# A change to a kernel

A Trainium2 kernel in raw Bass. Each change is traced through the code before it is run; then its result is given, and at the end why.

## The inputs

From the reference program:

~~~python
D_MODEL = 1024
BATCH = 1
SEQ = 256
DEPTH = 2
N_A = DEPTH // 2
N_B = DEPTH - N_A
LRU_WIDTH = D_MODEL
LRU_HEADS = 8
LRU_BLOCK = LRU_WIDTH // LRU_HEADS
LRU_CONV = 4
LRU_C = 8.0
N_HEADS = 8
HEAD_DIM = D_MODEL // N_HEADS
Q_BLOCK = 128
D_FF = 3 * D_MODEL
FFN_CONV = 3
DN_ALPHA = (2 * DEPTH) ** 0.25
DN_BETA = (8 * DEPTH) ** -0.25
LN_EPS = 1e-5
GRID_W = 64
CTX_LEN = 256
A_GROUPS = 4
A_GROUP_DIM = 128
A_WIDTH = A_GROUPS * A_GROUP_DIM
B_WIDTH = 512
CONV_WIDTH = 31
CONV_PAD = (CONV_WIDTH - 1) // 2
AB_IN = A_WIDTH + 2 * B_WIDTH
AB_MIX = A_WIDTH + B_WIDTH
C_HEADS = 4
C_KV_HEADS = 2
C_GROUP = C_HEADS // C_KV_HEADS
C_HEAD_DIM = 128
C_WIDTH = C_HEADS * C_HEAD_DIM
C_KV_WIDTH = C_KV_HEADS * C_HEAD_DIM
D_HEADS = 4
D_NOPE = 128
D_ROPE = 64
D_V = 128
Q_LORA = 384
KV_LORA = 256
D_WIDTH = D_HEADS * D_V
CD_IN = C_WIDTH + 2 * C_KV_WIDTH + Q_LORA + KV_LORA + D_ROPE
CD_MIX = C_WIDTH + D_WIDTH
ROPE_THETA = 10000.0
N_GROUPS = 4
EXPERTS_PER_GROUP = 8
TOP_K = 2
def setup_inputs(seed=0):
    out = dict(first_inputs(seed))
    for name, value in second_inputs(seed + 1).items():
        if name != "x":
            out[name + "_2"] = value
    return out
def setup_inputs(seed=0):
    import zlib
    import numpy as np
    out = dict(_drawn_inputs(seed))
    spreads = {}
    factors = {'lru_b_in': 3.617,
     'lru_conv_b': 4.266,
     'lru_b_gates': 8.0,
     'lru_b_out': 6.014,
     'ffn_conv_b': 6.565,
     'ctx_2': 3.014,
     'norm_mix_g_2': 3.889,
     'conv_b_2': 7.22,
     'conv_norm_g_2': 5.1,
     'q_norm_g_2': 8.0,
     'k_norm_g_2': 8.0,
     'cq_norm_g_2': 8.0,
     'ckv_norm_g_2': 8.0,
     'router_grp_b_2': 8.0,
     'router_exp_b_2': 5.64}
    for name, (base, spread) in spreads.items():
        noise = np.random.default_rng([zlib.crc32(name.encode()), seed]).standard_normal(out[name].shape)
        drawn = base * np.exp(spread * noise) if base else spread * noise
        out[name] = __import__('jax').numpy.asarray(drawn.astype(out[name].dtype))
    for name, factor in factors.items():
        out[name] = (out[name] * factor).astype(out[name].dtype)
    return out
~~~

## The kernel

This version passes the check below. Parts that the changes do not touch are left out, as marked.

~~~python
from contextlib import ExitStack
import numpy as np
import concourse.bass as bass
from concourse import mybir
ALU = mybir.AluOpType
ACT = mybir.ActivationFunctionType
AX = mybir.AxisListType
F32 = mybir.dt.float32
BF16 = mybir.dt.bfloat16
I32 = mybir.dt.int32
ds = bass.ds
P = 128
D = 1024
KT = D // P
S = 256
# ... lines 16 to 22 left out
MSLOTS = 6
# ... lines 24 to 27 left out
NE = 32
B = 64
# ... lines 30 to 47 left out
TAB = {}
# ... lines 49 to 54 left out
    TAB[_name] = _at
    _at += _cols
NTAB = _at
# ... lines 58 to 84 left out
    put("iota", np.tile(p, (P, 1)).astype(np.float64))
# ... lines 86 to 109 left out
def build(nc, a):
    ctx = ExitStack()
    with ctx:
        def sb(name, shape, dt=F32):
            return ctx.enter_context(nc.sbuf_tensor(name, shape, dt))
        def sem(name):
            return ctx.enter_context(nc.semaphore(name))
# ... lines 117 to 119 left out
        X = sb("X", [P, KT, N2])
        H, S3 = (ring[:, MSLOTS + j, :].rearrange("p (k n) -> p k n", k=KT) for j in range(2))
        S1 = sb("S1", [P, KT, N2])
        S2 = sb("S2", [P, KT, N2])
        vec = sb("vec", [P, NVEC])
        tab = sb("tab", [P, NTAB])
# ... lines 126 to 130 left out
        rw = sb("rw", [P, 2, KT, 36])
        rb = sb("rb", [1, 2, 36])
        zb = sb("zb", [P, CH], BF16)
        rt = sb("rt", [P, 1024])
# ... lines 135 to 137 left out
        T = ctx.enter_context(nc.psum_tensor("T", [P, 8, 512], F32))
        def tabv(name, n, off=0, rows=P):
            return tab[0:rows, TAB[name] + off:TAB[name] + off + n]
        def vc(name, i=0, n=1):
            return vec[:, VEC[name] + i:VEC[name] + i + n]
        ident, ones = tabv("ident", P), tabv("ones", P)
        def flat(t):
            return t[:, :, :].rearrange("p a n -> p (a n)")
        def part(t, off, *dims):
            n = int(np.prod(dims))
            v = flat(t)[:, off:off + n]
            if len(dims) == 2:
                return v.rearrange("p (a b) -> p a b", a=dims[0])
            if len(dims) == 3:
                return v.rearrange("p (a b c) -> p a b c", a=dims[0], b=dims[1])
            return v
        x1 = X[:, :, 0:S]
        y_rows = nc.dram_tensor("y_rows", (max(NBLK) * B, D), F32, kind="Internal").ap()
# ... lines 156 to 184 left out
        add("out_cd", [cols(a["w_out_cd"], CH * i, CH) for i in range(2)], (0, 1))
        before_moe = [c0["in_cd"], len(chunks)]
        def slot(c, k=KT, n=CH):
            return ring[:, slot_of[c], 0:k * n].rearrange("p (k n) -> p k n", k=k)
        def mslot(s, k=KT, n=CH):
            return ring[:, s, 0:k * n].rearrange("p (k n) -> p k n", k=k)
        w_landed = sems("w_landed", SLOTS)
        full, free = sems("bank_full", 4), sems("bank_free", 4)
# ... lines 193 to 202 stand in the diff
            return T[:, u % 4, 0:n]
        def pair(u):
            return T[:, u % 4, :].rearrange("p (a n) -> p a n", a=2)
        def take(pe, u):
            if u >= 4:
                pe.wait_ge(free[u % 4], u // 4)
        def got(eng, u):
            eng.wait_ge(full[u % 4], u // 4 + 1)
        def read(eng, u):
            eng.wait_ge(free[u % 4], u // 4 + 1)
# ... lines 213 to 252 left out
        act_own, dve_own = sem("act_own"), sem("dve_own")
        s_out = sem("s_out")
        r = {k: sem(k) for k in (
            "ge", "gx", "m_ready", "dest", "planned", "zeroed", "m_full", "sg", "hm", "hT_full", "hT", "xT", "tr",
            "y_full", "m_act", "oh", "oh_own", "y_to", "y_all", "cb")}
# ... lines 258 to 265 left out
        def first_turn(eng, l):
            return 1 + eng.value_load(plan[0:1, 0, 0:1], min_val=NE // 2 - 1, max_val=NBLK[0] // 2 - 1) if l else 0
        def final_turn(eng, l, t0):
            return t0 + eng.value_load(plan[0:1, l, 0:1], min_val=NE // 2 - 1, max_val=NBLK[l] // 2 - 1)
        def turn_of_layer(i, t0, l):
            return i if l == 0 else nc.s_assert_within(i - t0, 0, NBLK[l] // 2 - 1, skip_runtime_bounds_check_because=
                                                       "the loop runs from t0 over at most that many turns")
        ybr, xp, xbr, gi, gr, av = (part(S1, 0, 8, S), part(S1, 2048, 8, S), part(S2, 0, 8, S),
                                    part(S2, 2048, 8, S), part(S3, 0, 8, S), part(S3, 2048, 8, S))
        m2, uu, hs = part(H, 0, 8, S), part(H, 2048, 8, S), part(S1, 2048, 8, S)
        hy, lo = part(S3, 0, 8, S), part(S2, 2048, 8, S)
        lns, lxc, lsq = part(H, 0, 8, S), part(S3, 2048, 8, S), part(S3, 0, 8, S)
        hab, gT = part(S1, 0, 2, 2, S), part(S1, 1024, 2, S)
        macc, mrow = part(S1, 1536, 2, 2, CH), part(S1, 3584, CH)
        kT, vv, qT, oT = part(S1, 0, 8, S), part(S1, 2048, 2, D), part(S2, 0, 8, S), part(S2, 2048, 8, S)
        zs, ze, zl, zw = part(S3, 0, 2, 512), part(S3, 1024, 2, 512), part(S3, 2048, 2, 512), part(S3, 3072, 2, 512)
# ... lines 282 to 288 stand in the diff
        qk, vC, cq = part(S1, 0, 4, 512), part(S1, 2048, 4, 256), part(S1, 3072, 3, S)
        ckv, kr, qn, qr = part(S2, 0, 2, 512), part(S2, 1024, 512), part(S2, 1536, 4, S), part(S2, 2560, 4, S)
        cdsq, cdr = part(S3, 0, 4, 512), part(H, 2048, 4, 512)
        kn, vD = part(S3, 0, 4, 512), part(S3, 2048, 4, 512)
        rtmp = part(H, 0, 4, 512)
        pp, pt, oo = part(H, 0, 2, 512), part(H, 1024, 2, 512), part(H, 2048, 8, S)
        def kt8(t, k, n=S):
            return t[:, k, 0:n]
        TT = [NTOK[l] // P for l in range(2)]
        nsq0 = [0, 4, 6, 10, 14, 18]
        ACT_F = ACT.Identity
        @block.sync
        def _(sp_):
            def released(c, i=0):
# ... lines 303 to 314 left out
                sp_.wait_ge(full[u % 4], u // 4 + 1)
# ... lines 316 to 347 left out
            def moe(l):
# ... lines 349 to 359 left out
                t0 = first_turn(sp_, l)
                for j, u in ((1, (u0["out_ab"] + 7, so_u["c", 15])[l]), (0, u0[f"rows{l}"] + 2 * TT[l] - 1)):
                    sp_.wait_ge(full[u % 4], u // 4 + 1)
# ... lines 363 to 392 left out
                sp_.wait_ge(r["m_full"], 2 * t0 + 3)
# ... lines 394 to 422 left out
        def _(pe):
            def landed(c):
                pe.wait_ge(w_landed[slot_of[c]], 16 * nth[c])
            def dense(c, n_tiles, rhs, u, width, k_tiles=KT, n=CH, m0=0, ready=None):
                w = slot(c, k_tiles, n)
                per = 512 // width
                for m in range(n_tiles):
# ... lines 430 to 437 left out
                    if m % per == per - 1 or m == n_tiles - 1:
                        ins.then_inc(full[(u + m // per) % 4], 1)
# ... lines 440 to 449 left out
            def keep_busy(n, bank_=5):
                for _ in range(n):
                    pe.matmul(T[:, bank_, :], zb[:, 0:P], zb[:, :], start=True, stop=True)
            def layer_norm(i):
# ... lines 454 to 466 left out
                if i % 2 == 0:
                    for b in range(4):
                        ins = pe.matmul(T[:, 4 + b, :], zb[:, 0:P], zb[:, :], start=True, stop=False,
                                        skip_group_check=True)
                    if i == 0:
                        ins.then_inc(g_used, 2)
                else:
                    keep_busy(6)
                pe.wait_ge(ln_rs, i + 1)
                spread(S, LN_STD).then_inc(ln_bc, 1)
                keep_busy(4, 1)
            def ffn(l):
                base = c0[f"ffn{l}"]
                with pe.Fori(0, NJ // 2) as i:
                    for p in range(2):
                        ca, cb, cd = (base + 5 * p + j for j in (0, 1, 4))
                        wa, wb, wd = slot(ca), slot(cb), slot(cd, MJ, D)
                        def up(m):
                            pe.wait_ge(f_conv, i * 8 + (4 * p + 24 * l + m + 1))
                            for h, w in ((0, wa), (1, wb)):
                                for k in range(KT):
                                    if p == 0 and m == 0 and h == 0:
                                        pe.wait_ge(x_ready, 16 * l + k + 1)
                                    ins = pe.matmul(T[:, m % 2, h * S:(h + 1) * S], w[:, k, m * P:(m + 1) * P],
                                                    x1[:, k, :], start=(k == 0), stop=(k == KT - 1))
                            ins.then_inc(f_full, 1)
                        def down(m):
                            pe.wait_ge(g_ready, i * 8 + (4 * p + 24 * l + m + 3))
                            for d in range(KT):
                                ins = pe.matmul(T[:, 4 + d // 2, (d % 2) * S:(d % 2 + 1) * S], wd[:, m, d * P:(d + 1) * P],
                                                gT[:, m % 2, :], start=False, stop=False, skip_group_check=True)
# ... lines 498 to 510 left out
                        for q in range(4):
                            ins = pe.matmul(T[32 * q:32 * q + 32, 2, :], ones[:, 0:32], macc[:, q // 2, q % 2, :],
# ... lines 513 to 516 left out
                        for m in range(4):
                            ins = pe.transpose(T[:, 3, m * P:(m + 1) * P], mrow[:, m * P:(m + 1) * P], ident)
                        ins.then_inc(mod_turned, 1)
            def norm_sums(r, k_tiles=KT, n=N2, sq=S1, off=0):
# ... lines 521 to 523 left out
                    ins = quarter_sums(sq[:, off + k, 0:n], n, k == 0, k == k_tiles - 1)
                ins.then_inc(n_ms, 1)
            def norm_spread(r, n=N2):
                pe.wait_ge(n_rs, r + 1)
                spread(n).then_inc(n_bc, 1)
            def norm(r, k_tiles=KT, n=N2, sq=S1, off=0):
                norm_sums(r, k_tiles, n, sq, off)
                keep_busy(6)
                norm_spread(r, n)
# ... lines 533 to 550 stand in the diff
                        u = u0[f"rows{l}"] + 2 * t + hf
                        take(pe, u)
                        for k in range(4):
                            ins = pe.transpose(bank(u)[:, k * P:(k + 1) * P],
                                               H[:, 4 * hf + k, t * P:(t + 1) * P], ident)
                        ins.then_inc(full[u % 4], 1)
                keep_busy(8)
                pe.wait_ge(r["m_ready"], l + 1)
# ... lines 559 to 568 stand in the diff
                for t in range(tt):
                    ins = pe.matmul(bank(u)[:, 0:NE], ones, m_[:, t, :], start=(t == 0), stop=(t == tt - 1))
                ins.then_inc(full[u % 4], 1)
            def experts(l):
                t0 = first_turn(pe, l)
                if l == 0:
                    pe.sem_inc(r["m_full"], 2)
                    pe.sem_inc(r["y_full"], 2)
                def turn_tokens(i):
                    pe.wait_ge(r["xT"], 2 * i + 1)
                    pe.wait_ge(r["oh"], i + 1)
                    for k in range(KT):
                        for t in range(TT[l]):
                            ins = pe.matmul(T[:, 6 + k // 4, (k % 4) * P:(k % 4 + 1) * P],
                                            hrow[:, t, k * P:(k + 1) * P], onehot[:, t, :],
                                            start=(t == 0), stop=(t == TT[l] - 1))
                    ins.then_inc(r["tr"], 1)
                def up(i, s, at, sems_, nth_):
                    for j in range(2):
                        pe.wait_ge(sems_[j], 16 * nth_)
                    pe.wait_ge(r["xT"], 2 * i + (s + 2))
                    w = ring[:, at:at + 2, :]
                    for k in range(KT):
                        for c in range(2):
                            ins = pe.matmul(T[c * B:(c + 1) * B, s, :].rearrange("p (g n) -> p g n", g=2),
                                            xgT[:, k, s * B:(s + 1) * B],
# ... lines 595 to 597 left out
                def turn_hidden(i, s):
                    pe.wait_ge(r["hm"], 2 * i + (s + 1))
                    for j in range(2):
                        ins = pe.transpose(T[:, 2, j * P:(j + 1) * P], hm[:, s, j * P:(j + 1) * P], ident)
                    ins.then_inc(r["hT_full"], 1)
                def down(i, s):
                    pe.wait_ge(r["landed"][3 * s + 2], 16 * i + 16)
                    pe.wait_ge(r["m_act"], 2 * i + (s + 1))
                    pe.wait_ge(r["hT"], 2 * i + (s + 1))
                    wd = mslot(3 * s + 2, MJ, D)
                    for f in range(MJ):
                        off = (f % 2) * P + (f // 2) * B
                        for n in range(2):
                            ins = pe.matmul(T[n * B:(n + 1) * B, 4 + s, :], hT[:, s, off:off + B],
                                            wd[:, f, n * 512:(n + 1) * 512], start=(f == 0), stop=(f == MJ - 1))
                    ins.then_inc(r["y_full"], 1)
# ... lines 614 to 620 stand in the diff
                pe.wait_ge(r["planned"], l + 1)
                ql = final_turn(pe, l, 0)
                tl = t0 + ql
                def turn(i, at, sems_, nth_):
                    turn_hidden(i, 0)
                    turn_tokens(i + 1)
                    up(i, 1, 3, second, i + 1)
                    down(i, 0)
# ... lines 629 to 631 left out
                with pe.Fori(0, PAIRS) as q:
                    turn(t0 + 2 * q, MSLOTS, odd, q + 1)
                    turn(t0 + 2 * q + 1, 0, even, q + 2)
                with pe.Fori(2 * PAIRS, ql) as q:
                    turn(t0 + q, 0, even, q - (PAIRS - 2))
# ... lines 637 to 641 left out
                keep_busy(80 - 20 * l, 1)
            def combine(l):
                tt = TT[l]
                pe.wait_ge(r["cb"], 4 + 2 * l)
                per = 4 // tt
                for k in range(KT):
                    u = u0[f"comb{l}"] + k // per
                    if k % per == 0:
                        take(pe, u)
                    for t in range(tt):
                        c = (k % per) * tt + t
                        ins = pe.transpose(bank(u)[:, c * P:(c + 1) * P],
                                           part(S1, 0, 4, D)[:, t, k * P:(k + 1) * P], ident)
                    if k % per == per - 1:
                        ins.then_inc(full[u % 4], 1)
# ... lines 657 to 667 left out
            for h in range(8):
                u = u0["gates"] + h
                take(pe, u)
# ... lines 671 to 674 left out
                ins.then_inc(full[u % 4], 1)
# ... lines 676 to 690 left out
            for j in range(2):
                c = c0["kv"] + 2 + j
                landed(c)
                for t in range(2):
# ... lines 695 to 699 left out
                    ins.then_inc(full[u % 4], 1)
# ... lines 701 to 706 left out
            for what, h in att_order:
# ... lines 708 to 725 left out
                ins.then_inc(full[u % 4], 1)
# ... lines 727 to 747 left out
            for g in range(4):
                for st in range(2):
# ... lines 750 to 754 left out
                    ins.then_inc(full[u % 4], 1)
            for g in range(4):
# ... lines 757 to 765 left out
                ins.then_inc(full[u % 4], 1)
# ... lines 767 to 785 left out
            for m in range(4):
                out_ab(m, range(4, 8)).then_inc(full[(u + m) % 4], 1)
            for m in range(4, 8):
                take(pe, u + m)
                out_ab(m, range(8)).then_inc(full[(u + m) % 4], 1)
# ... lines 791 to 800 left out
            for t in range(4):
# ... lines 802 to 806 left out
                if t % 2 == 1:
                    ins.then_inc(full[(u + 4 + t // 2) % 4], 1)
# ... lines 809 to 817 left out
            ins.then_inc(full[(u + 10) % 4], 1)
# ... lines 819 to 823 left out
            ins.then_inc(full[u % 4], 1)
# ... lines 825 to 827 left out
            ins.then_inc(full[(u + 1) % 4], 1)
            pe.wait_ge(cd_sq, 2)
            for j in range(4):
                take(pe, u + 2 + j)
                pe.matmul(bank(u + 2 + j), ones, cdsq[:, j, :], start=True, stop=True)\
                    .then_inc(full[(u + 2 + j) % 4], 1)
# ... lines 834 to 837 left out
            for h in range(4):
# ... lines 839 to 843 left out
                if h % 2 == 1:
                    ins.then_inc(full[(u + h // 2) % 4], 1)
            for h in range(4):
# ... lines 847 to 851 left out
                if h % 2 == 1:
                    ins.then_inc(full[(u + 2 + h // 2) % 4], 1)
# ... lines 854 to 857 left out
            for h in range(4):
# ... lines 859 to 862 left out
                ins.then_inc(full[(u + h) % 4], 1)
            for t in range(4):
# ... lines 865 to 870 left out
                ins.then_inc(full[(u + 4 + t) % 4], 1)
            u = u0["rope_c"]
            pe.wait_ge(cd_qk, 1)
            for j in range(3):
# ... lines 875 to 877 left out
                pe.matmul(out, tabv("swap", P), rhs, start=True, stop=True).then_inc(full[(u + j) % 4], 1)
            u = u0["rope_d"]
            read(pe, u0["uq"] + 3)
            for j in range(3):
                take(pe, u + j)
                rhs = part(S2, 2560 + 512 * j, 512)[0:64, :] if j < 2 else kr[0:64, 0:S]
                pe.matmul(bank(u + j, 512 if j < 2 else S)[0:64, :], tabv("swap", 64, rows=64), rhs,
                          start=True, stop=True).then_inc(full[(u + j) % 4], 1)
# ... lines 886 to 888 left out
            for what, n in so_order:
# ... lines 890 to 903 left out
                else:
                    read(pe, so_u["b", n])
                    for k in range(4):
                        v = (vC[:, k, (h // 2) * P:(h // 2 + 1) * P] if h < 4 else
                             vD[:, k, (h - 4) * P:(h - 3) * P])
                        ins = pe.matmul(bank(u, P), v, pt[:, n % 2, k * P:(k + 1) * P],
                                        start=(k == 0), stop=(k == 3))
                ins.then_inc(full[u % 4], 1)
            read(pe, so_u["c", 15])
# ... lines 913 to 922 left out
        def _(act):
            own = Chain(act, act_own)
            A = nc.scalar.activation
            def layer_norm(i):
                nc.scalar.preload_act_table(ACT.Sqrt)
                for j in range(4):
                    act.wait_ge(ln_xc, 4 * i + j + 1)
                    A(lsq[:, 2 * j:2 * j + 2, :], lxc[:, 2 * j:2 * j + 2, :], ACT.Square).then_inc(ln_sq, 1)
                act.wait_ge(ln_var, i + 1)
                A(std[:, 0, 0:S // 4], T[:, LN_VAR, 0:S // 4], ACT.Sqrt, scale=1.0 / D, bias=LN_EPS).then_inc(ln_std, 1)
                for k in range(KT):
                    act.wait_ge(ln_nrm, 8 * i + k + 1)
                    A(x1[:, k, :], lns[:, k, :], ACT_F, bias=vc("ln_b", 8 * i + k)).then_inc(x_ready, 1)
            def ffn(l):
                nc.scalar.preload_act_table(ACT.Gelu_apprx_tanh)
                with act.Fori(0, NJ // 2) as i:
                    for t, m in ((t, t % 4) for t in range(8)):
                        for h in range(2):
# ... lines 941 to 945 left out
                            A(hab[:, m % 2, h, :], T[:, m % 2, h * S:(h + 1) * S], ACT_F,
# ... lines 947 to 949 left out
                        A(hab[:, m % 2, 0, :], hab[:, m % 2, 0, :], ACT.Gelu_apprx_tanh).then_inc(f_gelu, 1)
                        if m == 3:
                            act.wait_ge(mod_sum, i * 2 + (t // 4 + NJ * l + 1))
                            A(mrow, T[:, 2, :], ACT.Copy).then_inc(mod_row, 1)
            def norm(r, src, k_tiles=KT, n=N2, sq=S1, off=0, wait=None, shift=None, table=None):
                nc.scalar.preload_act_table(ACT.Sqrt)
                for j in range(k_tiles // 2):
                    if wait is not None:
                        wait(2 * j + 1)
                    A(sq[:, off + 2 * j:off + 2 * j + 2, 0:n], src[:, 2 * j:2 * j + 2, 0:n],
                      ACT.Square).then_inc(n_sq, 1)
                act.wait_ge(n_ms, r + 1)
                A(std[:, 0, 0:n // 4], T[:, 7, 0:n // 4], ACT.Sqrt, scale=1.0 / (k_tiles * P), bias=RMS_EPS).then_inc(n_std, 1)
                if table is not None:
                    nc.scalar.preload_act_table(table)
                if shift is not None:
                    l, w, q = shift
                    streams = n // S
                    for k in range(KT):
                        act.wait_ge(n_nrm, 8 * q + k + 1)
                        for v in range(streams):
                            ins = A(H[:, k, v * S:(v + 1) * S], H[:, k, v * S:(v + 1) * S], ACT_F,
                                    bias=modv[:, l, 24 * w + k, v:v + 1])
                        ins.then_inc(h_ready, 1)
            def evac(u, out, n=512, rows=P, in_=None, scale=1.0, func=ACT_F, bias=0.0):
                got(act, u)
                A(out, bank(u, n)[0:rows, :] if in_ is None else in_, func, scale=scale, bias=bias)\
# ... lines 977 to 990 stand in the diff
                t0 = first_turn(act, l)
                ql = final_turn(act, l, 0)
                tl = t0 + ql
                if l == 0:
                    for s in range(4):
                        act.sem_inc(r["y_st"][s], 32 * (2 * PAIRS + 1))
                    act.sem_inc(r["m_act"], 2)
                act.wait_ge(r["zeroed"], 16 * 4)
                def gate(i, s):
                    act.wait_ge(r["m_full"], 2 * i + (s + 3))
                    A(sg[:, s, :], T[:, s, 0:256], ACT.Silu).then_inc(r["sg"], 1)
                def hand_over(q, s, first=False):
                    i = t0 + q
# ... lines 1004 to 1006 left out
                    A(yb[:, s, :], T[:, 4 + s, :], ACT.Copy).then_inc(r["m_act"], 1)
                    act.wait_ge(r["m_act"], 2 * i + (s + 3))
                    act.sem_inc(r["y_out"][l], 1)
                def store(q, s):
                    i = t0 + q
# ... lines 1012 to 1014 left out
                    A(yb[:, s, :], T[:, 4 + s, :], ACT.Copy).then_inc(r["m_act"], 1)
# ... lines 1016 to 1018 left out
                    for n in range(2):
                        act.dma_start(y_rows[ds(at * (2 * B) + s * B, B), n * 512:(n + 1) * 512],
                                      yb[n * B:(n + 1) * B, s, :]).then_inc(r["y_st"][2 * l + s], 16)
                def turn(q, out, **how):
                    gate(t0 + q, 1)
                    out(q, 0, **how)
                    gate(t0 + q + 1, 0)
                    out(q, 1, **how)
                gate(t0, 0)
# ... lines 1028 to 1038 left out
            act.dma_start(x1, a["xT"].rearrange("(k p) n -> p k n", p=P)).then_inc(s_x, 16)
            act.wait_ge(s_const, 16 * N_CONST)
            act.dma_start(tab[:, :], a["tab"]).then_inc(s_tab, 16)
            act.wait_ge(s_sp, 1)
            A(sp[:, 1, :], sp[:, 0, :], ACT.Exp, scale=-1.0).then_inc(s_sp, 1)
            act.wait_ge(s_const, 16 * N_CONST)
            A(cs[:, :], vc("c", 0, 16), ACT.Sigmoid).then_inc(s_cs, 1)
            for i in range(4):
                u = u0["lru_x"] + i
                got(act, u)
                for j in range(2):
                    m = 2 * i + j
                    ins = A(xp[:, m, :], pair(u)[:, j, :], ACT_F, bias=vc("lru_b_in", 8 + m))
                ins.then_inc(free[u % 4], 1)
            def gelu_branch(i, u):
                got(act, u)
                for j in range(2):
                    m = 2 * i + j
                    ins = A(ybr[:, m, :], pair(u)[:, j, :], ACT.Gelu_apprx_tanh, bias=vc("lru_b_in", m))
                ins.then_inc(free[u % 4], 1)
            gelu_branch(0, u0["lru_y0"])
            for h in range(8):
# ... lines 1061 to 1063 left out
                A(gr[:, h, :], pair(u)[:, 1, :], ACT.Sigmoid, bias=vc("lru_b_gates", 8 + h))\
                    .then_inc(free[u % 4], 1)
            read(act, u0["gates"] + 7)
            act.wait_ge(s_sp, 3)
            for k in range(8):
                A(av[:, k, :], gr[:, k, :], ACT.Exp, scale=sp[:, 6, k:k + 1])
                A(m2[:, k, :], gr[:, k, :], ACT.Exp, scale=sp[:, 7, k:k + 1]).then_inc(a_ready, 1)
            act.wait_ge(m2_ready, 1)
            A(m2[:, :, :], m2[:, :, :], ACT.Sqrt).then_inc(mult_ready, 1)
            for i in range(1, 4):
                gelu_branch(i, u0["lru_y1"] + i - 1)
            for j in range(4):
# ... lines 1076 to 1079 left out
                ins.then_inc(free[u % 4], 1)
# ... lines 1081 to 1088 left out
            for h in range(NH + 2):
                if h < NH:
# ... lines 1091 to 1096 left out
                    A(ze[:, h % 2, :], ze[:, h % 2, :], ACT.Ln, bias=1.0).then_inc(at_ln, 1)
                if 1 <= h <= NH:
                    act.wait_ge(at_e, h)
                    A(zw[:, (h - 1) % 2, :], zw[:, (h - 1) % 2, :], ACT.Exp).then_inc(at_w0, 1)
# ... lines 1101 to 1119 left out
            norm(1, S3, 4, sq=S1, off=4, wait=lambda k: act.wait_ge(yc_ready, k + 1), table=ACT.Silu)
            for m in range(4):
                act.wait_ge(yn_ready, m + 1)
                A(S3[:, m, :], S3[:, m, :], ACT.Silu).then_inc(yb_ready, 1)
            norm(2, X, sq=S2, wait=lambda k: read(act, u0["out_ab"] + k), shift=(0, 1, 1), table=ACT.Exp)
            route(0)
            experts(0)
            norm(3, X, sq=S2, wait=lambda k: read(act, u0["comb0"] + k), shift=(1, 0, 2))
# ... lines 1128 to 1141 left out
            A(part(S3, 3072, 1024), part(S2, 0, 1024), ACT.Square).then_inc(cd_sq, 1)
            A(flat(S3)[:, 0:2048], flat(S1)[:, 0:2048], ACT.Square).then_inc(cd_sq, 1)
# ... lines 1144 to 1159 left out
            for n in range(16 + 2):
                if n < 16:
# ... lines 1162 to 1167 left out
                    A(pp[:, n % 2, :], bank(so_u["a", n]), ACT.Exp, scale=scale, bias=rt[:, 2 * n:2 * n + 1],
                      accum_out=rt[:, 64 + 2 * n:65 + 2 * n]).then_inc(free[so_u["a", n] % 4], 1)
# ... lines 1170 to 1172 left out
            norm(4, X, n=S, wait=lambda k: read(act, u0["out_cd"] + k // 2), shift=(1, 1, 3), table=ACT.Exp)
            route(1)
            experts(1)
            norm(5, X, n=S, sq=S2, wait=lambda k: read(act, u0["comb1"] + k // 2))
        @block.vector
        def _(dve):
            own = Chain(dve, dve_own)
            V = nc.vector
            STT = V.scalar_tensor_tensor
            def layer_norm(i):
# ... lines 1183 to 1187 left out
                V.reciprocal(std[:, 1, 0:S // 4], std[:, 0, 0:S // 4]).then_inc(ln_rs, 1)
# ... lines 1189 to 1193 left out
            def residual(units, i):
                for j, u in enumerate(units):
# ... lines 1196 to 1200 left out
                    ins.then_inc(free[u % 4], 1)
            def ffn(l):
# ... lines 1203 to 1226 left out
                def conv_groups(i, p):
                    for m in range(4):
                        t = 4 * p + m
                        b = m % 2
                        def tap(h, w, shift):
                            cw = 3 * 48 * l + w * 48 + 24 * h + t
                            return STT(out=hab[:, b, h, shift:S], in0=T[:, b, h * S:(h + 1) * S - shift],
# ... lines 1234 to 1247 left out
                def mod_result(i, p):
                    dve.wait_ge(mod_turned, i * 2 + (p + NJ * l + 1))
                    bias = vec[:, ds(i * 16 + (8 * p + VEC["mod_b"] + 48 * l), 8)]
                    sums = T[:, 3, :].rearrange("p (m j v n) -> p j m v n", m=4, j=2, v=2)
                    for j in range(2):
                        ins = V.tensor_tensor(modv[:, l, ds(i * 16 + (8 * p + 4 * j), 4), :], sums[:, j, :, :, 0],
                                              bias[:, 4 * j:4 * j + 4].unsqueeze(2).to_broadcast([P, 4, 2]),
# ... lines 1255 to 1275 left out
                for k in range(KT):
                    STT(out=lns[:, k, :], in0=x1[:, k, :], scalar=ALPHA,
                        in1=T[:, 4 + k // 2, (k % 2) * S:(k % 2 + 1) * S], op0=ALU.mult, op1=ALU.add)\
                        .then_inc(ln_src, 1)
            def norm(r, gain, n=N2, out=H, q=None):
                dve.wait_ge(n_std, r + 1)
                V.reciprocal(std[:, 1, 0:n // 4], std[:, 0, 0:n // 4]).then_inc(n_rs, 1)
                dve.wait_ge(n_bc, r + 1)
                for k in range(KT):
                    for v in range(n // S):
                        ins = STT(out=out[:, k, v * S:(v + 1) * S], in0=X[:, k, v * S:(v + 1) * S],
                                  scalar=gain(k, v), in1=T[:, 6, v * S:(v + 1) * S], op0=ALU.mult, op1=ALU.mult)
                    ins.then_inc(n_nrm, 1)
            def add_gated(u, k, l, which, width, half_=None):
                for v in range(width // S):
                    src = bank(u)[:, v * S:(v + 1) * S] if half_ is None else pair(u)[:, half_, :]
                    ins = STT(out=X[:, k, v * S:(v + 1) * S], in0=src, scalar=modv[:, l, which * 8 + k, v:v + 1],
                              in1=X[:, k, v * S:(v + 1) * S], op0=ALU.mult, op1=ALU.add)
                return ins
            rel = rt[:, 720:728]
            def rows(l, turn, n):
                step = 4 // TT[l]
                for t in range(TT[l]):
                    oh = onehot[:, t, :]
                    V.tensor_scalar(oh, tabv("iota", P), rel[:, t:t + 1], None, ALU.is_equal)\
                        .then_inc(r["oh_own"], step)
                    dve.wait_ge(r["oh_own"], (0 if turn is None else turn * 5) + (n + step * (t + 1)))
# ... lines 1303 to 1308 stand in the diff
                    dve.sem_inc(r["xT"], 1)
# ... lines 1310 to 1316 stand in the diff
                cnt, nb, ends, st = (rt[:, 752 + 32 * j:784 + 32 * j] for j in range(4))
                bc = lambda x, w: x.to_broadcast([P, tt, w])
# ... lines 1319 to 1337 stand in the diff
                    own(STT(out=tmp, in0=tmp, scalar=-100.0, in1=iota(NE), op0=ALU.mult, op1=ALU.add))
                    own(V.tensor_reduce(i_, tmp, AX.X, ALU.min))
                    own(V.tensor_tensor(oh, tmp, bc(i_, NE), ALU.is_equal))
                    if oh is oh1:
# ... lines 1342 to 1353 stand in the diff
                V.tensor_copy(cnt, bank(u + 1, NE)).then_inc(free[(u + 1) % 4], 1)
                read(dve, u + 1)
                own(V.tensor_tensor(tmp_th(nth), cnt.unsqueeze(2).to_broadcast([P, NE, nth]),
                                tab[:, TAB["thresh"]:TAB["thresh"] + nth].unsqueeze(1).to_broadcast([P, NE, nth]),
                                ALU.is_gt))
                own(V.tensor_reduce(nb.unsqueeze(2), tmp_th(nth), AX.X, ALU.add))
                own(V.tensor_scalar(nb, nb, -1.0, 0.0, ALU.add, ALU.max))
                own(V.tensor_tensor_scan(ends, ones[:, 0:NE], nb, 0.0, ALU.mult, ALU.add))
                own(V.tensor_tensor(st, ends, nb, ALU.subtract))
                own(STT(out=st, in0=tab[:, TAB["iota"]:TAB["iota"] + NE], scalar=-1.0, in1=st, op0=ALU.mult, op1=ALU.add))
                own(V.tensor_scalar(st, st, float(B), float(B * (NE - 1)), ALU.mult, ALU.add))
                got(dve, u)
                rank = bank(u, n).rearrange("p (t e) -> p t e", t=tt)
                own(STT(out=tmp, in0=iota(NE), scalar=float(B), in1=rank, op0=ALU.mult, op1=ALU.add))
                own(V.tensor_scalar(far, rank, float(B), None, ALU.is_ge))
                own(V.tensor_tensor(far, far, st.unsqueeze(1).to_broadcast([P, tt, NE]), ALU.mult))
                V.tensor_tensor(tmp, tmp, far, ALU.add).then_inc(free[u % 4], 1)
                read(dve, u)
                own(V.tensor_tensor(oh1, oh1, tmp, ALU.mult))
                own(V.tensor_tensor(oh2, oh2, tmp, ALU.mult))
                own(V.tensor_reduce(gm, oh1, AX.X, ALU.add))
# ... lines 1375 to 1381 stand in the diff
                io = tab[0:1, TAB["iota"]:TAB["iota"] + nb_]
                fl = rt[0:1, 880:880 + nb_ + 1]
                for j in range(1, 3):
                    read(dve, u0[f"rows{l}"] + 2 * tt - j)
                own(V.tensor_copy(fl[:, 1:NE + 1], io[:, 0:NE]))
                own(V.tensor_tensor(cmp_, ends[0:1, :].unsqueeze(1).to_broadcast([1, nx, NE]),
                                    io[:, 0:nx].unsqueeze(2).to_broadcast([1, nx, NE]), ALU.is_le))
                own(V.tensor_reduce(fl[:, NE + 1:nb_ + 1].unsqueeze(2), cmp_, AX.X, ALU.add))
                own(V.tensor_scalar(fl[:, NE + 1:nb_ + 1], fl[:, NE + 1:nb_ + 1], float(NE - 1), None, ALU.min))
                own(V.tensor_scalar(cmp_[:, 0, 0:nx // 2], io[:, 0:nx // 2], 2.0, ends[0:1, NE - 1:NE], ALU.mult,
                                    ALU.is_lt))
# ... lines 1393 to 1398 stand in the diff
                own(V.tensor_tensor(to, to, cnt[:, 0:n], ALU.add))
                V.tensor_copy(rows_to[:, :], to).then_inc(r["y_to"], 1)
            def tmp_th(nth):
                return rt[:, 384:384 + NE * nth].rearrange("p (e j) -> p e j", e=NE)
            def experts(l):
# ... lines 1404 to 1415 stand in the diff
                    V.tensor_tensor(hm[:, s, :].rearrange("p (a q) -> p a q", a=2), paired(sg[:, s, :]),
                                    paired(T[:, s, 256:512]), ALU.mult).then_inc(r["hm"], 1)
# ... lines 1418 to 1425 stand in the diff
                    rows(l, i, 5 - l)
                    gated(i, 0)
                    hidden(i, 0)
                    tokens(i + 1, 0)
                    gated(i, 1)
                    tokens(i + 1, 1)
                    hidden(i, 1)
                for s in range(2):
                    gated(tl, s)
                    hidden(tl, s)
            def combine(l):
                tt = TT[l]
                v3 = lambda off: rt[:, off:off + tt]
                w1, w2 = v3(740), v3(744)
                g0, g1 = part(S1, 0, 4, D), part(S2, 0, 4, D)
                for t in range(tt):
                    dve.wait_ge(r["cg"][t], 32 * (l + 1))
                    own(V.tensor_scalar(g0[:, t, :], g0[:, t, :], w1[:, t:t + 1], None, ALU.mult))
                    STT(out=g0[:, t, :], in0=g1[:, t, :], scalar=w2[:, t:t + 1], in1=g0[:, t, :],
                        op0=ALU.mult, op1=ALU.add).then_inc(r["cb"], 1)
                per = 4 // tt
                for k in range(KT):
                    u = u0[f"comb{l}"] + k // per
                    got(dve, u)
                    ins = add_gated(u, k, l, 5, tt * P, None if per == 1 else k % 2)
                    if k % per == per - 1:
                        ins.then_inc(free[u % 4], 1)
            V.memset(zb[:, :], 0.0).then_inc(s_zero, 1)
            dve.wait_ge(s_const, 16 * N_CONST)
            STT(out=sp[:, 0, :], in0=vc("lru_a", 0, 8), scalar=-1.0, in1=vc("lru_a", 0, 8), op0=ALU.mult, op1=ALU.max)\
# ... lines 1456 to 1459 left out
            own(V.reciprocal(t_, t_))
# ... lines 1461 to 1468 left out
            own(STT(out=q_, in0=q_, scalar=2.0, in1=t_, op0=ALU.mult, op1=ALU.add))
# ... lines 1470 to 1473 left out
            for k in range(8):
                read(dve, u0["lru_x"] + k // 2)
                cw = lambda t: vc("lru_conv_w", 8 * t + k)
                own(V.tensor_scalar(xbr[:, k, :], xp[:, k, :], cw(3), vc("lru_conv_b", k), ALU.mult, ALU.add))
                for t in (2, 1, 0):
                    sh = 3 - t
                    ins = STT(out=xbr[:, k, sh:S], in0=xp[:, k, 0:S - sh], scalar=cw(t), in1=xbr[:, k, sh:S],
# ... lines 1481 to 1507 left out
            for j in range(4):
                u = u0["v"] + j
                got(dve, u)
                V.tensor_copy(vv[:, j % 2, (j // 2) * 512:(j // 2 + 1) * 512], bank(u))\
                    .then_inc(free[u % 4], 1)
            dve.wait_ge(s_tab, 16)
            mask = tabv("mask", 512)
            for h in range(NH + 1):
# ... lines 1516 to 1528 left out
                if h < NH:
# ... lines 1530 to 1535 left out
                    ins.then_inc(free[u % 4], 1)
# ... lines 1537 to 1553 left out
            def gated(m):
# ... lines 1555 to 1559 left out
                ins.then_inc(free[u % 4], 1)
# ... lines 1561 to 1583 left out
            V.reciprocal(std[:, 1, 0:P], std[:, 0, 0:P]).then_inc(n_rs, 1)
# ... lines 1585 to 1588 left out
            for k in range(KT):
                u = u0["out_ab"] + k
                got(dve, u)
                add_gated(u, k, 0, 2, N2).then_inc(free[u % 4], 1)
# ... lines 1593 to 1616 left out
            for j in range(3):
# ... lines 1618 to 1623 left out
                ins.then_inc(free[(u + j) % 4], 1)
# ... lines 1625 to 1631 left out
            for j in range(3):
# ... lines 1633 to 1640 left out
                ins.then_inc(free[(u + j) % 4], 1)
# ... lines 1642 to 1647 left out
            for n in range(16 + 1):
# ... lines 1649 to 1660 left out
                if n >= 1:
# ... lines 1662 to 1664 left out
                    V.tensor_copy(pt[:, i % 2, :], bank(so_u["b", i]))\
                        .then_inc(free[so_u["b", i] % 4], 1)
            for j in range(4):
# ... lines 1668 to 1671 left out
                ins.then_inc(free[u % 4], 1)
# ... lines 1673 to 1678 left out
        def _(pool):
# ... lines 1680 to 1695 left out
            def moe(l):
                tt = TT[l]
# ... lines 1698 to 1751 left out
~~~

## The check

Each version is built for the chip and then run in the instruction-level simulator with its race detector on. The run must end, and the outputs must be finite and agree with the reference within bounds. A version can fail by a data race, a semaphore race, a deadlock, NaN or inf, wrong values, a read of memory that it has not written, or a refusal by the build. The simulator fills memory that was never written with NaN and refuses most reads of bytes that still belong to an earlier tile. The race detector takes semaphore waits and drains, with what follows from them, as order. Queue order serves between TensorE's matmuls and transposes, except in the row-tile case below; on another engine it does not order a compute instruction's write after an earlier compute instruction's read, whatever the distance. It also counts as data races, when nothing orders them, two engines on one PSUM bank and 32-partition quadrant, reads included; two matmuls from different row tiles of one tiling mode into one bank and quadrant; and two Pool instructions in which different Q7 cores both read or both write the same 16 partitions, the cores being counted from each operand's start partition. A wait on an engine's compute instruction covers its earlier compute instructions. Most reads of SBUF or PSUM bytes last written under another tensor's name are refused, padding included.

## Change 1, to the kernel above

~~~diff
--- before.py
+++ after.py
@@ -193,10 +193,10 @@
         u0, n_units = {}, 0
         for name, n in [("lru_x", 4), ("lru_y0", 1), ("gates", 8), ("lru_y1", 3), ("lru_out", 4), ("k", 4), ("v", 4), ("q", 4),
                         ("att", 3 * NH), ("attn_out", 4), ("in_ab", 12), ("dft1", 8), ("dft2", 4), ("out_ab", 8),
-                        ("lgT0", 1), ("logit0", 1), ("rows0", 8), ("rank0", 2), ("comb0", 8),
+                        ("logit0", 1), ("rows0", 8), ("rank0", 2), ("comb0", 8),
                         ("in_cd", 11), ("ss", 6), ("uq", 4), ("ukv", 8), ("rope_c", 3), ("rope_d", 3),
                         ("soft", 48), ("out_cd", 4),
-                        ("lgT1", 1), ("logit1", 1), ("rows1", 4), ("rank1", 2), ("comb1", 4)]:
+                        ("logit1", 1), ("rows1", 4), ("rank1", 2), ("comb1", 4)]:
             u0[name] = n_units
             n_units += n
         def bank(u, n=2 * S):
@@ -282,7 +282,6 @@
         U = part(S2, 0, 4, 2, S + 2 * PADC)
         fa = part(H, 0, 4, 4, 256)
         hrow = part(S2, 0, 4, D)
-        lgT = part(S1, 0, 512)[0:36, :]
         yb = part(S1, 3072, 2, 512)
         xgT, sg, hm, hT = part(S1, 0, 8, P), part(S1, 1024, 2, 256), part(S1, 1536, 2, 256), part(S1, 2048, 2, 256)
         onehot = part(S1, 2560, 4, P)
@@ -533,18 +532,16 @@
                 keep_busy(6)
             def route(l):
                 tt = TT[l]
-                u, n = u0[f"lgT{l}"], tt * P
+                u = u0[f"logit{l}"]
                 take(pe, u)
-                pe.matmul(bank(u, n)[0:36, :], rb[0:1, l, :], ones[0:1, 0:1].to_broadcast([1, n]), start=True, stop=False)
+                lg = bank(u, tt * 36).rearrange("p (t e) -> p t e", t=tt)
+                pe.matmul(lg, ones[0:1, :], rb[0:1, l, :].unsqueeze(1).to_broadcast([1, tt, 36]), start=True, stop=False,
+                          skip_group_check=True)
                 for k in range(KT):
                     pe.wait_ge(h_ready, 16 * l + 8 + k + 1)
-                    ins = pe.matmul(bank(u, n)[0:36, :], rw[:, l, k, :], H[:, k, 0:n], start=False, stop=(k == KT - 1))
-                ins.then_inc(full[u % 4], 1)
-                read(pe, u)
-                u = u0[f"logit{l}"]
-                take(pe, u)
-                for t in range(tt):
-                    ins = pe.transpose(bank(u)[:, t * 36:(t + 1) * 36], lgT[:, t * P:(t + 1) * P], ident[0:36, 0:36])
+                    for t in range(tt):
+                        ins = pe.matmul(lg[:, t, :], H[:, k, t * P:(t + 1) * P], rw[:, l, k, :], start=False,
+                                        stop=(k == KT - 1), skip_group_check=True)
                 ins.then_inc(full[u % 4], 1)
                 for t in range(tt):
                     for hf in range(2):
@@ -559,10 +556,11 @@
                 m_ = rt[:, 0:tt * NE].rearrange("p (t e) -> p t e", t=tt)
                 u = u0[f"rank{l}"]
                 take(pe, u)
-                for t in range(tt):
-                    for s in range(t + 1):
-                        ins = pe.matmul(bank(u)[:, t * NE:(t + 1) * NE], tabv("before", P) if s == t else ones,
-                                        m_[:, s, :], start=(s == 0), stop=(s == t))
+                pe.matmul(bank(u)[:, 0:tt * NE], tabv("before", P), rt[:, 0:tt * NE], start=True, stop=False,
+                          skip_group_check=True)
+                for d in range(1, tt):
+                    ins = pe.matmul(bank(u)[:, d * NE:tt * NE], ones, rt[:, 0:(tt - d) * NE], start=False,
+                                    stop=(d == tt - 1), skip_group_check=True)
                 ins.then_inc(full[u % 4], 1)
                 u += 1
                 take(pe, u)
@@ -614,7 +612,6 @@
                 for j in range(1, 5):
                     if 2 * TT[l] >= j:
                         read(pe, u0[f"rows{l}"] + 2 * TT[l] - j)
-                keep_busy(24 - 8 * l)
                 even, odd, second = r["a_even"][2 * l:2 * l + 2], r["a_odd"][2 * l:2 * l + 2], r["landed"][3:5]
                 turn_tokens(t0)
                 up(t0, 0, 0, even, 1)
@@ -977,14 +974,12 @@
                     .then_inc(free[u % 4], 1)
             def route(l):
                 tt = TT[l]
-                u = u0[f"lgT{l}"]
-                evac(u, lgT[:, 0:tt * P], in_=bank(u, tt * P)[0:36, :])
                 for j in range(2 * tt):
                     u = u0[f"rows{l}"] + j
                     evac(u, hrow[:, j // 2, :].rearrange("p (k q) -> p k q", k=KT)[:, :, (j % 2) * 64:(j % 2 + 1) * 64],
                          in_=bank(u).rearrange("p (q k) -> p k q", k=KT))
                 act.wait_ge(r["ge"], l + 1)
-                A(rt[:, 512:512 + 5 * tt], rt[:, 512:512 + 5 * tt], ACT.Exp).then_inc(r["gx"], 1)
+                A(rt[:, 992:992 + 5 * tt], rt[:, 992:992 + 5 * tt], ACT.Exp).then_inc(r["gx"], 1)
             def experts(l):
                 nc.scalar.preload_act_table(ACT.Silu)
                 act.wait_ge(r["planned"], l + 1)
@@ -1303,6 +1298,12 @@
                     ins = STT(out=oh, in0=tabv("iota", P), scalar=rel[:, 4 + t:5 + t], in1=oh, op0=ALU.is_equal,
                               op1=ALU.add)
                 ins.then_inc(r["oh"], 1)
+            def tokens(i, s):
+                if s == 0:
+                    dve.wait_ge(r["tr"], i + 1)
+                V.tensor_copy(xgT[:, :, s * B:(s + 1) * B],
+                              T[:, 6:8, :].rearrange("p a (k n) -> p (a k) n", k=4)[:, :, s * B:(s + 1) * B])\
+                    .then_inc(r["xT"], 1)
             def route(l):
                 tt = TT[l]
                 if l == 0:
@@ -1310,7 +1311,7 @@
                 n = tt * NE
                 v3 = lambda off, w: rt[:, off:off + tt * w].rearrange("p (t e) -> p t e", t=tt)
                 M, oh1, oh2, tmp = v3(0, NE), v3(128, NE), v3(256, NE), v3(384, NE)
-                ge, gap = v3(512, 4), v3(512 + 4 * tt, 1)
+                ge, gap = v3(992, 4), v3(992 + 4 * tt, 1)
                 lg, t4, ohg = v3(544, 36), v3(688, 4), v3(704, 4)
                 far = v3(544, NE)
                 gm, gi_, m1, i1, m2_, w1, w2, gp = (v3(720 + 4 * j, 1) for j in range(8))
@@ -1319,19 +1320,18 @@
                 iota = lambda w: tab[:, TAB["iota"]:TAB["iota"] + w].unsqueeze(1).to_broadcast([P, tt, w])
                 u = u0[f"logit{l}"]
                 got(dve, u)
-                ins = V.tensor_copy(lg, bank(u, tt * 36).rearrange("p (t e) -> p t e", t=tt))
-                ins.then_inc(free[u % 4], 1)
-                read(dve, u)
-                G, E = lg[:, :, 0:4], lg[:, :, 4:36]
+                lgp = bank(u, tt * 36).rearrange("p (t e) -> p t e", t=tt)
+                G, E = lgp[:, :, 0:4], lg[:, :, 4:36]
                 own(V.tensor_reduce(gm, G, AX.X, ALU.max))
-                own(V.tensor_tensor(ge, G, bc(gm, 4), ALU.subtract))
                 own(V.tensor_tensor(t4, G, bc(gm, 4), ALU.is_equal))
                 own(STT(out=t4, in0=t4, scalar=-100.0, in1=iota(4), op0=ALU.mult, op1=ALU.add))
                 own(V.tensor_reduce(gi_, t4, AX.X, ALU.min))
                 own(V.tensor_tensor(ohg, t4, bc(gi_, 4), ALU.is_equal))
                 own(V.tensor_scalar(ohg, ohg, -1.0, 1e30, ALU.add, ALU.mult))
-                E4 = E.rearrange("p t (g e) -> p t g e", g=4)
-                own(V.tensor_tensor(E4, E4, ohg.unsqueeze(3).to_broadcast([P, tt, 4, 8]), ALU.add))
+                groups = lambda v: v.rearrange("p t (g e) -> p t g e", g=4)
+                own(V.tensor_tensor(groups(E), groups(lgp[:, :, 4:36]), ohg.unsqueeze(3).to_broadcast([P, tt, 4, 8]), ALU.add))
+                V.tensor_tensor(ge, G, bc(gm, 4), ALU.subtract).then_inc(free[u % 4], 1)
+                read(dve, u)
                 for m_, i_, oh in ((m1, i1, oh1), (m2_, i1, oh2)):
                     own(V.tensor_reduce(m_, E, AX.X, ALU.max))
                     own(V.tensor_tensor(tmp, E, bc(m_, NE), ALU.is_equal))
@@ -1342,12 +1342,17 @@
                         own(STT(out=E, in0=oh, scalar=-2e30, in1=E, op0=ALU.mult, op1=ALU.add))
                 V.tensor_tensor(M, oh1, oh2, ALU.add).then_inc(r["m_ready"], 1)
                 V.tensor_tensor(gap, m2_, m1, ALU.subtract).then_inc(r["ge"], 1)
-                dve.wait_ge(r["gx"], l + 1)
-                own(V.tensor_reduce(gp, ge, AX.X, ALU.add))
-                own(V.tensor_scalar(w1, gap, 1.0, None, ALU.add))
-                own(V.tensor_tensor(w1, w1, gp, ALU.mult))
-                own(V.reciprocal(w1, w1))
-                own(V.tensor_tensor(w2, w1, gap, ALU.mult))
+                u = u0[f"rank{l}"]
+                got(dve, u)
+                t0 = first_turn(dve, l) if l else 0
+                slot1 = rt[:, 704:704 + 2 * tt].rearrange("p (t e) -> p t e", t=tt)
+                STT(out=slot1, in0=bank(u, n).rearrange("p (t e) -> p t e", t=tt)[:, :, 0:2], scalar=1.0,
+                    in1=M[:, :, 0:2], op0=ALU.add, op1=ALU.mult).then_inc(r["oh_own"], 4)
+                dve.wait_ge(r["oh_own"], t0 * 5 + (4 - l))
+                V.tensor_tensor(onehot[:, 0:tt, :].rearrange("p t (e j) -> p t e j", e=2),
+                                tab[:, TAB["iota"] + 1:TAB["iota"] + 1 + B].unsqueeze(1).unsqueeze(1)
+                                .to_broadcast([P, tt, 2, B]),
+                                slot1.unsqueeze(3).to_broadcast([P, tt, 2, B]), ALU.is_equal).then_inc(r["oh"], 1)
                 u = u0[f"rank{l}"]
                 got(dve, u + 1)
                 nth = NTOK[l] // B
@@ -1375,7 +1380,9 @@
                 own(V.tensor_reduce(gi_, oh2, AX.X, ALU.add))
                 own(V.tensor_copy(dst[:, 0:tt, 0:1], gm))
                 V.tensor_copy(dst[:, 0:tt, 1:2], gi_).then_inc(r["dest"], 1)
-                rows(l, first_turn(dve, l) if l else None, -l)
+                if l == 1:
+                    tokens(t0, 0)
+                    tokens(t0, 1)
                 nb_ = NBLK[l]
                 nx = nb_ - NE
                 cmp_ = flat(S1)[0:1, 2048:2048 + nx * NE].rearrange("p (b e) -> p b e", b=nx)
@@ -1393,6 +1400,15 @@
                 own(V.tensor_reduce(fl[:, 0:1], cmp_[:, 0, 0:nx // 2], AX.X, ALU.add))
                 own(V.tensor_scalar(fl[:, 0:1], fl[:, 0:1], float(NE // 2 - 1), None, ALU.add))
                 V.tensor_copy(plan[0:1, l, 0:nb_ + 1], fl).then_inc(r["planned"], 1)
+                if l == 0:
+                    tokens(t0, 0)
+                    tokens(t0, 1)
+                dve.wait_ge(r["gx"], l + 1)
+                own(V.tensor_reduce(gp, ge, AX.X, ALU.add))
+                own(V.tensor_scalar(w1, gap, 1.0, None, ALU.add))
+                own(V.tensor_tensor(w1, w1, gp, ALU.mult))
+                own(V.reciprocal(w1, w1))
+                own(V.tensor_tensor(w2, w1, gap, ALU.mult))
                 n, io, to = 4 * PAIRS, TAB["iota"], rt[:, 936:936 + 4 * PAIRS]
                 own(V.tensor_scalar(to, tab[:, io:io + n], float(2 * B), tabv("row_at", 1, 1), ALU.mult, ALU.add))
                 own(V.tensor_scalar(cnt, cnt, tabv("row_at", 1), float(2 ** 20), ALU.is_le, ALU.mult))
@@ -1404,12 +1420,6 @@
                 t0 = first_turn(dve, l)
                 dve.wait_ge(r["planned"], l + 1)
                 tl = final_turn(dve, l, t0)
-                def tokens(i, s):
-                    if s == 0:
-                        dve.wait_ge(r["tr"], i + 1)
-                    V.tensor_copy(xgT[:, :, s * B:(s + 1) * B],
-                                  T[:, 6:8, :].rearrange("p a (k n) -> p (a k) n", k=4)[:, :, s * B:(s + 1) * B])\
-                        .then_inc(r["xT"], 1)
                 def gated(i, s):
                     dve.wait_ge(r["sg"], 2 * i + (s + 1))
                     paired = lambda v: v.rearrange("p (q a) -> p a q", a=2)
@@ -1418,8 +1428,6 @@
                 def hidden(i, s):
                     dve.wait_ge(r["hT_full"], 2 * i + (s + 1))
                     V.tensor_copy(hT[:, s, :], T[:, 2, 0:256]).then_inc(r["hT"], 1)
-                tokens(t0, 0)
-                tokens(t0, 1)
                 with dve.Fori(t0, tl) as i:
                     V.tensor_scalar(rel, rel, -float(P), None, ALU.add).then_inc(r["oh_own"], 1)
                     dve.wait_ge(r["oh_own"], i * 5 + (5 - l))
~~~

### Trace

1. Hunks in order.
 - Unit table: `lgT0` and `lgT1` go, so every later unit shifts by one or two.
 - The `lgT` view (S1 columns 0 to 511) is removed.
 - PE `route`: logits are built directly, token-major, in the `logit{l}` bank.
 - PE rank: one `before` matmul plus tt-1 shifted `ones` matmuls.
 - PE `experts`: `keep_busy(24 - 8 * l)` (bank 5) goes.
 - ACT `route`: no lgT evacuation; Exp moves to rt 992.
 - DVE: `tokens` moves out of `experts`. ge/gap move to 992, and logits are read from PSUM. The first `onehot` is built from the rank bank. `tokens(t0, ...)` moves into `route`, and the gate weights are computed after the plan.

2. Do the shifted units stay consistent? Each unit uses `u % 4` for its bank and `u // 4` for its count. The names come from `u0`, and one PE fill, one consumer `free` and one table entry vanish together. Sync's `u0[f"rows{l}"] + 2 * TT[l] - 1` follows the table. The two rank units are still filled and freed once each: `free[(u + 1) % 4]` on cnt, `free[u % 4]` on the add of `far`. The counts balance.

3. Logit matmuls, l=0, tt=4. The first is `pe.matmul(lg, ones[0:1, :], rb...to_broadcast([1, tt, 36]), start=True...)`: K=1, M=128, 144 columns, 576 bytes of a 2 KiB bank. By the Trainium skill's PSUM page, it clears the bank's bits over all four quadrants and sets them for the 144 columns. The next 32 matmuls have `start=False`, stationary `H[:, k, t*P:(t+1)*P]` [128,128], moving `rw` [128,36], so each adds to the bias. Both operands are in SBUF and the output in PSUM. K=1 followed by K=128 is a change of tiling mode, not two row tiles of one mode, and both start at row 0.

 `pe.wait_ge(h_ready, 16 * l + 8 + k + 1)` still precedes each k. Sync may overwrite H only after the last rows unit, which PE issues after these reads.

4. Who held the bank? `take(pe, u)` demands all earlier frees. Rows unit 3 (logit0+4) lands in the logit bank. Its `take` needs the DVE free, which now comes on `V.tensor_tensor(ge, G, bc(gm, 4), ALU.subtract)`, after all PSUM reads of G and of `lgp[:, :, 4:36]`. A wait on that instruction covers the earlier ones. Nothing in DVE up to there needs a rows unit, so no cycle forms.

5. DVE operands: each instruction has one PSUM input, the other (gm, ohg) being SBUF. The masking add has three free dims [tt,4,8]. E (columns 4:36 of `lg`) is fully written before its first reduce; columns 0:4 of `lg` are never read now. gm still holds the maximum when ge is formed, and `read(dve, u)` follows. The ge→ACT path is `r["ge"]` on the later gap instruction, which covers ge.

6. Can delaying the weights let something clobber ge/gap? `tmp_th(8)` covers 384 to 639, which would have hit 512; hence 992. There l=0 uses 992 to 1011, within 1024. `fl` starts at 880. `to` is 936 plus 4*PAIRS; `Fori(2 * PAIRS, ql)` with ql at least 15 suggests PAIRS at most 7, ending by 964. w1, w2 and gp sit at 740 to 751, cnt at 752. The late `gp`, `w1`, `w2` do not touch `rel` (720 to 727). The `gx` wait orders the Exp before the read, and `combine` reads w1 later behind own waits.

7. Rank algebra, tt=4: `before` gives block j its own prefix. d=1 adds M0,M1,M2 to blocks 1,2,3; d=2 adds M0,M1 to blocks 2,3; d=3 adds M0 to block 3. Block 3 gets M0+M1+M2, as the old loops gave. Bits are set over all 128 columns by the first matmul. For tt=2 only d=1 runs, with stop. Correct.

8. First one-hot. Old rows matched dest 0..127: 64e+rank for e in {0,1}, rank<64. For rank≥64, `far` adds st, giving at least 64*32. New: slot1=(rank+1)*M for experts 0 and 1, compared with iota 1..64. An unselected expert gives 0, no match; rank 0 gives 1, column 0; rank 63 gives 64, column 63; rank 64 gives 65, no match. Same matrix. M's same-engine read-after-write: `got(dve, u)` waits on a PE matmul that waited `m_ready`, so it is ordered. slot1 at 704 to 711 reuses ohg, whose last reader was owned.

9. Counters. `oh_own`, l=0: increment 4, wait 0+4; the loop's first decrement makes 5 and waits 5. After layer 0 with tl turns: 4+5tl, and t0=tl+1, so 5t0-1. Layer 1: +4 gives 5t0+3, and the wait is t0*5+3. Then +1 gives 5t0+4, and the loop waits i*5+4. A middle turn adds 5. `oh` rises once per route and once per loop turn: t0 before layer 1, t0+1 after, matching `oh, i + 1`. All hold.

10. Does `tokens` in `route` deadlock? It waits `tr >= t0+1`, raised by PE `turn_tokens(t0)`. That needs `xT >= 2*t0+1`: the initial `sem_inc` for l=0; for l=1 layer 0 leaves 1+2(tl+1)=2t0+1. It also needs `oh`, now incremented earlier. PE reaches it after reads of rows units freed by ACT, and before its own `planned` wait and before `up` waits on weights. The cycle does not close.

11. PE now runs ahead. `up` writes bank 0 once xT reaches 2t0+2, raised by DVE after `read(dve, u)` of rank and the cnt copy, so both rank banks are finished. Rows banks are covered by the four `read(pe, ...)`. After `tokens`, the route's DVE code reads only SBUF. Banks 6 and 7 were last read by the norm: bank 6 by DVE before `oh`, bank 7 by ACT before `n_std`, which DVE awaited.

12. S1 overlaps. onehot is 2560 to 3071 and xgT 0 to 1023. cmp_ starts at 2048 with nx*32 columns; NBLK is unseen, but cmp_ was already written after onehot. Earlier squares in S1 were read by PE before `n_ms`, which leads to `n_std`, awaited by DVE. The next onehot write follows `tokens(...,0)`, which waited `tr`, so PE's reads are complete. hrow evacuation by ACT waits for rows units, after PE's last read of S2 squares.

13. The removed `keep_busy` wrote only bank 5 and carried no semaphore. `rel`'s first decrement comes after owned instructions later than the dst copies, so that write-after-read is ordered. Pool's `moe` is left out, so its S1 or rt use cannot be traced.

14. Weighing: no fault traced. The riskiest new access is the early onehot/xgT pair with PE starting `up` before the plan; `dve.wait_ge(r["tr"], i + 1)` and the xT increments close it. The forecast is a pass, with residual doubt from the unseen Pool and rt users.

Verdict before the run: it passes the check (chance of passing: 84 in 100).

### Result

The version passed the check. It also gave the right result on a Trainium2 chip.

## Why change 1 passed

A near version failed with a data race:

~~~text
RaceCondition: Single-core race (core 0)
WRITE(rt) without proper synchronization with prior op WRITE(rt) which is Activation instruction #403, but this WRITE is only synchronized with Activation instructions through #400.
Prior Instruction I-6235 : ACT Activation wait:S[ge]>=1 out=[dt.float32@rt_set+512:[[1024, 128], [1, 20]]] in=[dt.float32@rt_set+512:[[1024, 128], [1, 20]], 0, 1, 0] func=ActivationFunctionType.Exp  update:S[gx]++1
[cut]
~~~

From that version to this one:

~~~diff
--- before.py
+++ after.py
@@ -980,5 +980,5 @@
                          in_=bank(u).rearrange("p (q k) -> p k q", k=KT))
                 act.wait_ge(r["ge"], l + 1)
-                A(rt[:, 512:512 + 5 * tt], rt[:, 512:512 + 5 * tt], ACT.Exp).then_inc(r["gx"], 1)
+                A(rt[:, 992:992 + 5 * tt], rt[:, 992:992 + 5 * tt], ACT.Exp).then_inc(r["gx"], 1)
             def experts(l):
                 nc.scalar.preload_act_table(ACT.Silu)
@@ -1312,5 +1312,5 @@
                 v3 = lambda off, w: rt[:, off:off + tt * w].rearrange("p (t e) -> p t e", t=tt)
                 M, oh1, oh2, tmp = v3(0, NE), v3(128, NE), v3(256, NE), v3(384, NE)
-                ge, gap = v3(512, 4), v3(512 + 4 * tt, 1)
+                ge, gap = v3(992, 4), v3(992 + 4 * tt, 1)
                 lg, t4, ohg = v3(544, 36), v3(688, 4), v3(704, 4)
                 far = v3(544, NE)
~~~

The easiest place to break is the delayed gate weights. The older kernel ran `dve.wait_ge(r["gx"], l + 1)` and read `ge` and `gap` before the threshold compare. The change moves that wait behind `planned`, so the scratch must survive the whole plan and ACT's Exp is no longer ordered before the compare.

For tt=4, `tmp_th` with nth=8 starts at rt column 384 and spans 32*8=256 columns, 384 to 639. At 512 the 20 gate columns, 512 to 531, lie inside it. The near run says so: the Exp `I-6235`, `out=[dt.float32@rt_set+512...[1, 20]]`, is Activation #403, while the later write to rt was ordered only through #400. The message does not name that write. In the printed DVE order, the only write to columns 512 to 531 between `ge`'s signal and the `gx` wait is the `ALU.is_gt` compare into `tmp_th(nth)`. By the printed code, that compare would destroy `ge` and `gap` before the late `gp` and `w1` read them, whichever side wins, so a chip would likely get wrong weights (not run).

The lines that keep this version right are `ge, gap = v3(992, 4), v3(992 + 4 * tt, 1)` and the matching Exp on `rt[:, 992:992 + 5 * tt]`: columns 992 to 1011, inside rt's 1024 and outside `tmp_th`. The deciding rule is the checker's, as its message applies it: a write to bytes another engine writes needs a semaphore path. In layer 1, nth=4 ends at 511, so no overlap arose.

The trace in hindsight. The forecast was right. Step 6 decided it: "`tmp_th(8)` covers 384 to 639, which would have hit 512; hence 992", which is exactly the near version's fault. The trace did not spell out that the Exp's own write loses its ordering, but it named the bytes and the cure. Recounting the logit columns (4*36=144), `oh_own` (5t0-1, then 5t0+3, then 5t0+4) and `xT` (2t0+1) agrees with the code. Step 6 inferred the PAIRS bound, step 12 lacked NBLK, and step 13 left Pool's `moe` open. The passing simulator run settles those doubts for the checker on this version, and the separate chip run gave the right result.

To carry over. When a wait and the reads behind it move later past scratch work on the same tensor, recompute the column range of every write in between, for the largest layer, against the operands still live and against the other engine's write that the wait used to order.
